# A change to a kernel

A Trainium2 kernel in Tile. Each change is traced through the code before it is run; then its result is given, and at the end why.

## The inputs

From the reference program:

~~~python
D_MODEL = 1024
BATCH = 1
SEQ = 2048
DEPTH = 1
DEC_BATCH = 8
DEC_SEQ = 16
PAST_LEN = 2048
CHUNK = 64
HEAD_DIM = 64
ATTN_WIDTH = D_MODEL // 2
N_Q_HEADS = ATTN_WIDTH // HEAD_DIM
N_KV_HEADS = 2
GROUP = N_Q_HEADS // N_KV_HEADS
KV_WIDTH = N_KV_HEADS * HEAD_DIM
WINDOW = 128
WINDOW_CHUNKS = WINDOW // CHUNK
CONV_CH = D_MODEL - ATTN_WIDTH
CONV_KERNEL = 31
D_FF = 4 * D_MODEL
PLE_DIM = 256
EPS = 1e-6
SPLITS = [ATTN_WIDTH, ATTN_WIDTH + KV_WIDTH, ATTN_WIDTH + 2 * KV_WIDTH, ATTN_WIDTH + 2 * KV_WIDTH + CONV_CH]
IN_WIDTH = ATTN_WIDTH + 2 * KV_WIDTH + 2 * CONV_CH
kernel_name = "hymba_swa_sink_conformer_stream_step"
_drawn_inputs = setup_inputs
def setup_inputs(seed: int = 0) -> dict:
    key = jax.random.key(seed)
    ks = jax.random.split(key, 32)
    f32 = jnp.float32
    def nrm(k, shape, scale):
        return jax.random.normal(k, shape, f32) * scale
    def gain(k, shape):
        return 1.0 + 0.05 * jax.random.normal(k, shape, f32)
    cache_rows = min(WINDOW, PAST_LEN)
    return {
        'x_prompt': nrm(ks[0], (BATCH, SEQ, D_MODEL), 1.0),
        'x_sample': nrm(ks[1], (DEC_BATCH, DEC_SEQ, D_MODEL), 1.0),
        'p_prompt': nrm(ks[2], (DEPTH, BATCH, SEQ, PLE_DIM), 1.0),
        'p_sample': nrm(ks[3], (DEPTH, DEC_BATCH, DEC_SEQ, PLE_DIM), 1.0),
        'cache_k': nrm(ks[4], (DEPTH, DEC_BATCH, cache_rows, N_KV_HEADS, HEAD_DIM), 1.0),
        'cache_v': nrm(ks[5], (DEPTH, DEC_BATCH, cache_rows, N_KV_HEADS, HEAD_DIM), 1.0),
        'state_conv': nrm(ks[6], (DEPTH, DEC_BATCH, CONV_KERNEL - 1, CONV_CH), 0.5),
        'norm_mix': gain(ks[7], (DEPTH, D_MODEL)),
        'w_in': nrm(ks[8], (DEPTH, D_MODEL, IN_WIDTH), D_MODEL ** -0.5),
        'sinks': nrm(ks[9], (DEPTH, N_Q_HEADS), 0.5),
        'conv_w': nrm(ks[10], (DEPTH, CONV_KERNEL, CONV_CH), CONV_KERNEL ** -0.5),
        'conv_b': nrm(ks[11], (DEPTH, CONV_CH), 0.02),
        'ln_g': gain(ks[12], (DEPTH, CONV_CH)),
        'ln_b': nrm(ks[13], (DEPTH, CONV_CH), 0.02),
        'attn_out_g': gain(ks[14], (DEPTH, ATTN_WIDTH)),
        'conv_out_g': gain(ks[15], (DEPTH, CONV_CH)),
        'w_out': nrm(ks[16], (DEPTH, D_MODEL, D_MODEL), D_MODEL ** -0.5),
        'norm_ffn': gain(ks[17], (DEPTH, D_MODEL)),
        'w_up': nrm(ks[18], (DEPTH, D_MODEL, D_FF), D_MODEL ** -0.5),
        'w_down': nrm(ks[19], (DEPTH, D_FF, D_MODEL), D_FF ** -0.5),
        'norm_ple': gain(ks[20], (DEPTH, D_MODEL)),
        'w_ple_gate': nrm(ks[21], (DEPTH, D_MODEL, D_MODEL), D_MODEL ** -0.5),
        'w_ple': nrm(ks[22], (DEPTH, PLE_DIM, D_MODEL), PLE_DIM ** -0.5),
        'final_norm': gain(ks[23], (D_MODEL,)),
    }
def setup_inputs(seed=0):
    import zlib
    import numpy as np
    out = dict(_drawn_inputs(seed))
    spreads = {}
    factors = {'sinks': 8.0, 'ln_b': 5.602, 'norm_ple': 26.329}
    for name, (base, spread) in spreads.items():
        noise = np.random.default_rng([zlib.crc32(name.encode()), seed]).standard_normal(out[name].shape)
        drawn = base * np.exp(spread * noise) if base else spread * noise
        out[name] = __import__('jax').numpy.asarray(drawn.astype(out[name].dtype))
    for name, factor in factors.items():
        out[name] = (out[name] * factor).astype(out[name].dtype)
    return out
~~~

## The kernel

This version passes the check below.

~~~python
from contextlib import ExitStack, contextmanager
import concourse.bass as bass
import concourse.tile as tile
from concourse import mybir
from concourse.bass_utils import run_bass_kernel_spmd
from concourse.masks import make_identity
F32 = mybir.dt.float32
F32R = mybir.dt.float32r
AF = mybir.ActivationFunctionType
ALU = mybir.AluOpType
AX = mybir.AxisListType
PSUM = bass.MemoryType.PSUM
DRAM = bass.MemoryType.DRAM
P = 128
D = 1024
KD = D // P
SEQ = 2048
NPT = SEQ // P
NT = NPT + 1
DB = 8
DS = 16
CC = 512
KC = 31
HALO = KC - 1
DFF = 4096
NFF = DFF // P
PLE = 256
EPS = 1e-6
ALN = 512
CH = 64
NCHUNK = SEQ // CH
CACHE = 128
SCALE = 0.125
A_BLOCKS = [[0, 1, 2], [3, 4, 5], [6, 7, 8], [9, 10, 11], [12, 13, 14], [15, 16]]
CONV_A = [([0], (3,)), ([1, 2, 3, 4], (2, 3)), ([5, 6, 7, 8], (3,))]
CONV_LATE = [([9, 10, 11, 12], (3,)), ([13, 14, 15, 16], (3,))]
A_STEPS = {1: 4, 2: 4, 3: 3, 4: 3}
B_STEPS = (2, 1)
LATE_C = 1
BEHIND = 300
B_BLOCKS = [[0, 1, 2]] + [[1 + 2 * i, 2 + 2 * i] for i in range(1, NPT // 2)]
F_BLOCKS = [[1, 2, 3, 4], [5, 6, 7, 8], [9, 10, 11, 12], [13, 14, 15], [16, 0]]
FB = 4
GRP = 4
NW, RAW, XNB = 8, 3, 4
UPB = 3
EARLY = 7
PRE, PREO = 3000, 600
NRM, NRM2 = "avaa", "vavp"
TAILC, TAILP = 26, 28
@contextmanager
def later(tc, by):
    tc.cur_priority += by
    yield
    tc.cur_priority -= by
def hymba_layer(tc, a):
    nc = tc.nc
    ctx = ExitStack()
    with ctx:
        build(ctx, tc, nc, a)
def build(ctx, tc, nc, a):
    def col(t):
        return t * P
    def y_rows(t):
        if t == 0:
            return a["y_sample"]
        return a["y_prompt"][(t - 1) * P:t * P, :]
    dram = ctx.enter_context(tc.tile_pool(name="dram", bufs=1, space=DRAM))
    H = dram.tile([P, KD, 2, NT * P], F32, name="H")
    M = [dram.tile([P, 8, P], F32, name=f"M{t}") for t in range(NT)]
    X1 = [dram.tile([P, D], F32, name=f"X1_{t}") for t in range(NT)]
    X2 = [dram.tile([P, D], F32, name=f"X2_{t}") for t in range(NT)]
    const = ctx.enter_context(tc.tile_pool(name="const", bufs=1))
    ident = const.tile([P, P], F32, name="ident")
    make_identity(nc, ident)
    mhalf = const.tile([P, 2], F32, name="mhalf")
    nc.vector.memset(mhalf, -0.5)
    ones = const.tile([P, 2], F32, name="ones")
    nc.vector.memset(ones, 1.0)
    def rstd(out, ss, inv, w=1):
        e = nc.gpsimd
        e.tensor_scalar(out, ss, inv, EPS, ALU.mult, ALU.add)
        e.tensor_tensor(out, out, mhalf[:, 0:w], ALU.pow)
    rs1 = const.tile([P, NT], F32, name="rs1")
    vec = const.tile([P, 173], F32, name="vec")
    g_mix, g_b = vec[:, 0:8], vec[:, 8:12]
    g_attn, g_conv, g_ffn, g_ple = vec[:, 20:24], vec[:, 24:28], vec[:, 28:36], vec[:, 36:44]
    sinkp, sinks = vec[:, 44:48], vec[:, 48:49]
    cw = vec[:, 49:173].rearrange("p (j c) -> p j c", c=4)
    lnr = const.tile([P, 2, CC], F32, name="lnr")
    ors = const.tile([P, NT, 2], F32, name="ors")
    nsink = const.tile([P, 5], F32, name="nsink")
    nsinkp, nsinks = nsink[:, 0:4], nsink[:, 4:5]
    def pool(stack, name, bufs=2, side="left", space=None):
        kw = dict(space=space) if space is not None else dict(side=side)
        return stack.enter_context(tc.tile_pool(name=name, bufs=bufs, reuse_waits="tile", **kw))
    def split(hi, lo, src, eng=None):
        nc.scalar.copy(hi, src)
        (eng or nc.gpsimd).tensor_tensor(lo, src, hi.bitcast(F32), ALU.subtract)
    wpool = pool(ctx, "wpool", NW)
    def weight(src, scale=None, lo_eng=None):
        raw = wpool.tile([P, D], F32, name="raw", bufs=RAW, align_bytes=ALN)
        nc.sync.dma_start(raw, src)
        w = wpool.tile([P, 2, D], F32R, name="w", align_bytes=ALN)
        if scale is None:
            split(w[:, 0], w[:, 1], raw, lo_eng)
        else:
            nc.scalar.activation(w[:, 0], raw, AF.Copy, scale=scale)
            nc.vector.scalar_tensor_tensor(w[:, 1], raw, scale, w[:, 0].bitcast(F32), ALU.mult, ALU.subtract)
        return w
    cpool = pool(ctx, "cpool")
    psc = pool(ctx, "psc", 1, space=PSUM)
    mix = ExitStack()
    upool = pool(mix, "upool", 1)
    U = [(upool if i < 2 else cpool).tile([P, 4, HALO + 512], F32, name=f"U{i}", bufs=1) for i in range(4)]
    US = upool.tile([P, 4, DB, HALO + DS], F32, name="US", bufs=1)
    nc.gpsimd.memset(U[0][:, :, 0:HALO], 0.0)
    def conv_post(accs, off, t):
        tp = psc.tile([P, CC], F32, name="c")
        for cb in range(4):
            nc.tensor.transpose(tp[:, cb * P:(cb + 1) * P], accs[cb][:, off:off + P], ident)
        st = cpool.tile([P, 6], F32, name="st")
        mv = cpool.tile([P, 2], F32, name="mv")
        nc.vector.bn_stats(st, tp)
        nc.vector.bn_aggr(mv, st)
        rs = cpool.tile([P, 1], F32, name="lrs")
        rstd(rs, mv[:, 1:2], 1.0)
        nc.vector.scalar_tensor_tensor(tp, tp, mv[:, 0:1], lnr[:, 0], ALU.subtract, ALU.mult)
        z = cpool.tile([P, CC], F32, name="z", bufs=1)
        nc.vector.scalar_tensor_tensor(z, tp, rs, lnr[:, 1], ALU.mult, ALU.add)
        nc.scalar.activation(tp, z, AF.Tanh)
        nc.vector.scalar_tensor_tensor(z, tp, 1.0, z, ALU.add, ALU.mult)
        ss = cpool.tile([P, 1], F32, name="lss")
        nc.scalar.activation(tp, z, AF.Square, accum_out=ss)
        rstd(ors[:, t, 1:2], ss, 1.0 / CC)
        zt = psc.tile([P, CC], F32, name="c")
        for cb in range(4):
            nc.tensor.transpose(zt[:, cb * P:(cb + 1) * P], z[:, cb * P:(cb + 1) * P], ident)
        zc = cpool.tile([P, 4, P], F32, name="zc", tag="z", bufs=1)
        nc.scalar.copy(zc.rearrange("p k n -> p (k n)"), zt)
        nc.sync.dma_start(M[t][:, 4:8, :], zc)
    def conv_steps(tiles, pcb):
        n = len(tiles) * P
        c0 = (tiles[0] - 1) * P
        def shape(x):
            return x[:, 0:n].rearrange("p (b s) -> p b s", b=DB) if tiles[0] == 0 else x[:, 0:n]
        tall = [cpool.tile([P, 512], F32, name="acc", bufs=4) for _ in range(4)]
        accs = [shape(x) for x in tall]
        def view(cb, j):
            if tiles[0] == 0:
                return US[:, cb, :, j:j + DS]
            return U[c0 // 512][:, cb, c0 % 512 + j:c0 % 512 + j + n]
        own = [(cb, j) for cb in range(4) if cb not in pcb for j in range(KC)]
        per = len(own) // KC
        for j in range(KC):
            for cb in pcb:
                w_, acc = cw[:, j, cb:cb + 1], accs[cb]
                if j == 0:
                    nc.gpsimd.tensor_scalar(acc, view(cb, j), w_, g_b[:, cb:cb + 1], ALU.mult, ALU.add)
                else:
                    t = shape(cpool.tile([P, 512], F32, name="tap", align_bytes=ALN))
                    nc.scalar.activation(t, view(cb, j), AF.Copy, scale=w_)
                    nc.gpsimd.tensor_tensor(acc, acc, t, ALU.add)
            for cb, i in own[j * per:(j + 1) * per]:
                w_ = cw[:, i, cb:cb + 1]
                if i == 0:
                    pacc = shape(psc.tile([P, CC], F32, name="c"))
                    nc.vector.tensor_scalar(pacc, view(cb, i), w_, g_b[:, cb:cb + 1], ALU.mult, ALU.add)
                else:
                    nc.vector.scalar_tensor_tensor(accs[cb] if i == KC - 1 else pacc, view(cb, i), w_, pacc,
                                                   ALU.mult, ALU.add)
            yield
        for i, t in enumerate(tiles):
            conv_post(tall, i * P, t)
            yield
    def steps(gen, k, *after):
        with ExitStack() as st:
            st.enter_context(later(tc, BEHIND))
            for i in after:
                st.enter_context(tc.issue_after(i.ins))
            for _ in range(k):
                next(gen, None)
    conv_a = (x for block in CONV_A for x in conv_steps(*block))
    conv_l = (x for block in CONV_LATE for x in conv_steps(*block))
    pa = ExitStack()
    apool = pool(pa, "apool", side="right")
    psa = pool(pa, "psa", space=PSUM)
    xt_q = {}
    def load_x(t):
        xt = apool.tile([P, D], F32, name="xt", bufs=3)
        nc.sync.dma_start(xt, a["x"][t])
        xt_q[t] = xt
    w_ag = [None] * 8
    def load_w_in(i, lo_eng=None):
        return weight(a["w_in"][i].rearrange("p k n -> p (k n)"), 0.5 if 6 <= i < 10 else None, lo_eng)
    def norm_tile(t, first):
        xt = xt_q.pop(t)
        xn = apool.tile([P, D], F32, name="xn", bufs=3)
        ss = apool.tile([P, 1], F32, name="ss", bufs=4)
        nc.scalar.activation(xn, xt, AF.Square, accum_out=ss)
        rs = apool.tile([P, 1], F32, name="rs", bufs=4)
        rstd(rs, ss, 1.0 / D)
        if first:
            nc.vector.tensor_scalar(xn, xt, rs, None, ALU.mult)
        else:
            nc.scalar.activation(xn, xt, AF.Copy, scale=rs)
        return xn
    def transpose_split(dst, xns, gain, ps, tag, bufs):
        n = len(xns) * P
        for k in range(KD):
            tp = ps.tile([P, 512], F32, name=tag, bufs=bufs)
            for i, xn in enumerate(xns):
                nc.tensor.transpose(tp[:, i * P:(i + 1) * P], xn[:, k * P:(k + 1) * P], ident)
            d = dst(k)
            nc.scalar.activation(d[:, 0, 0:n], tp[:, 0:n], AF.Copy, scale=gain[:, k:k + 1])
            nc.vector.scalar_tensor_tensor(d[:, 1, 0:n], tp[:, 0:n], gain[:, k:k + 1],
                                           d[:, 0, 0:n].bitcast(F32), ALU.mult, ALU.subtract)
    def proj(ps, w, act, n):
        i = 0
        for k in range(KD):
            m = act(k)
            for wp, ap_ in ((0, 0), (0, 1), (1, 0)):
                nc.tensor.matmul(ps, w(wp, k), m[:, ap_, 0:n], start=(i == 0), stop=(i == 3 * KD - 1))
                i += 1
    for t in A_BLOCKS[0]:
        load_x(t)
    nc.sync.dma_start(vec, a["vec"])
    xns0 = [norm_tile(t, True) for t in A_BLOCKS[0]]
    w_ag[0] = load_w_in(6)
    w_ag[4] = load_w_in(10, nc.vector)
    nc.sync.dma_start(lnr, a["lnr"].partition_broadcast(P))
    nc.gpsimd.tensor_scalar(lnr, lnr, 0.5, None, ALU.mult)
    nc.vector.tensor_scalar(nsink, vec[:, 44:49], -1.0, None, ALU.mult)
    for bi, tiles in enumerate(A_BLOCKS):
        n = len(tiles) * P
        for t in tiles if bi else ():
            load_x(t)
        xns = [norm_tile(t, False) for t in tiles] if bi else xns0
        hns = [apool.tile([P, 2, 2, 384], F32R, name="hn", bufs=7, align_bytes=ALN) for _ in range(KD // 2)]
        transpose_split(lambda k: hns[k // 2][:, k % 2], xns, g_mix, psa, "tr", 3)
        for k in range(0, KD, 2):
            nc.sync.dma_start(H[:, k:k + 2, :, col(tiles[0]):col(tiles[0]) + n],
                              hns[k // 2][:, :, :, 0:n].bitcast(F32))
        if bi == 0:
            for i in (1, 5, 2, 6, 3, 7):
                w_ag[i] = load_w_in(6 + i)
            usr = apool.tile([P, D], F32, name="xt", bufs=3)[:, 0:960].rearrange("p (c b r) -> p c b r", c=4, b=DB)
            nc.sync.dma_start(usr, a["state_t"])
            for cb in range(4):
                nc.scalar.copy(US[:, cb, :, 0:HALO], usr[:, cb])
        for cb in range(4):
            pa_ = psa.tile([P, 512], F32, name="mm", bufs=4)
            proj(pa_[:, 0:n], lambda wp, k: w_ag[cb][:, wp, k * P:(k + 1) * P], lambda k: hns[k // 2][:, k % 2], n)
            pg_ = psa.tile([P, 512], F32, name="mm", bufs=4)
            proj(pg_[:, 0:n], lambda wp, k: w_ag[4 + cb][:, wp, k * P:(k + 1) * P], lambda k: hns[k // 2][:, k % 2], n)
            th = apool.tile([P, 384], F32, name="tg", bufs=2)
            ta = nc.scalar.activation(th[:, 0:n], pg_[:, 0:n], AF.Tanh, scale=0.5)
            o = 0
            if tiles[0] == 0:
                glu = nc.vector.scalar_tensor_tensor(
                    US[:, cb, :, HALO:HALO + DS], th[:, 0:P].rearrange("p (b s) -> p b s", b=DB), 1.0,
                    pa_[:, 0:P].rearrange("p (b s) -> p b s", b=DB), ALU.add, ALU.mult)
                o = P
            while o < n:
                c0 = col(tiles[0]) + o - P
                w = min(n - o, 512 - c0 % 512)
                ub, c0 = U[c0 // 512], HALO + c0 % 512
                glu = nc.vector.scalar_tensor_tensor(ub[:, cb, c0:c0 + w], th[:, o:o + w], 1.0, pa_[:, o:o + w],
                                               ALU.add, ALU.mult)
                o += w
            steps(conv_a, A_STEPS.get(bi, 0), glu, ta)
        for t in tiles:
            if t in (4, 8, 12):
                nc.gpsimd.tensor_copy(U[t // 4][:, :, 0:HALO], U[t // 4 - 1][:, :, 512:512 + HALO])
    pa.close()
    pb = ExitStack()
    psmp = ExitStack()
    spool = pool(psmp, "spool", 1, side="right")
    kn = spool.tile([P, DB, DS], F32, name="kn")
    qb = spool.tile([P, DB, 2, 4, DS], F32, name="qb")
    vtn = spool.tile([P, P], F32, name="vtn")
    bpool = pool(pb, "bpool", side="right")
    psb = pool(pb, "psb", space=PSUM)
    def load_h(tiles):
        hns = []
        for k in range(KD):
            h = bpool.tile([P, 2, 384], F32R, name="hnb", bufs=8, align_bytes=ALN)
            n = len(tiles) * P
            ld = nc.sync.dma_start(h[:, :, 0:n].bitcast(F32), H[:, k, :, col(tiles[0]):col(tiles[0]) + n])
            hns.append(h)
        return hns, ld
    wq = {}
    with later(tc, -PRE):
        hns0 = load_h(B_BLOCKS[0])
        for i in (4, 5, 0, 1, 2, 3):
            wq[i] = load_w_in(i, nc.vector if i in (4, 0, 2) else None)
    VA = {}
    def softmax(pl, sps, nk, npair, negs, sk):
        mx = pl.tile([P, 4], F32, name="mx")
        g = npair // len(sps)
        for i, s in enumerate(sps):
            nc.vector.tensor_reduce(mx[:, i * g:(i + 1) * g], s, AX.X, ALU.max)
        nm = pl.tile([P, 4], F32, name="nm")
        nc.vector.scalar_tensor_tensor(nm[:, 0:npair], mx[:, 0:npair], -SCALE, negs, ALU.mult, ALU.min)
        pr_ = pl.tile([P, 4, 192], F32, name="pr")
        den = pl.tile([P, 4], F32, name="den")
        for i in range(npair):
            nc.scalar.activation(pr_[:, i, 0:nk], sps[i // g][:, i % g, :], AF.Exp,
                                 bias=nm[:, i:i + 1], scale=SCALE, accum_out=den[:, i:i + 1])
        es = pl.tile([P, 4], F32, name="es")
        nc.vector.tensor_tensor(es[:, 0:npair], nm[:, 0:npair], sk, ALU.add)
        ex = nc.scalar.activation(es[:, 0:npair], es[:, 0:npair], AF.Exp)
        nc.vector.tensor_tensor(den[:, 0:npair], den[:, 0:npair], es[:, 0:npair], ALU.add)
        rc = pl.tile([P, 4], F32, name="rc")
        return pr_, rc, (nc.vector.reciprocal(rc[:, 0:npair], den[:, 0:npair]), ex)
    def chunk_attention(c, qt, qi, kt, mta, moff):
        npv = min(c, 2) * CH
        nk = npv + CH
        k0 = P + qi * CH - npv
        sps = []
        for kv in range(2):
            s = psb.tile([P, 512], F32, name="s")
            sv = s[:, 0:384].rearrange("p (g n) -> p g n", g=2)
            for p in range(2):
                nc.tensor.matmul(sv[:, p, 0:nk],
                                 qt[kv * 64:(kv + 1) * 64, qi, 2 * p:2 * p + 2].rearrange("p j q -> p (j q)"),
                                 kt[kv * 64:(kv + 1) * 64, k0:k0 + nk], start=True, stop=True)
            sps.append(sv[:, :, 0:nk])
        pr_, rc, last = softmax(bpool, sps, nk, 4, nsinkp, sinkp)
        for i in range(4):
            pv, ri = pr_[:, i, 0:nk], rc[:, i:i + 1]
            e_ = (NRM2 if c >= TAILC else NRM)[i]
            if e_ == 'a':
                nc.scalar.activation(pv, pv, AF.Copy, scale=ri)
            else:
                (nc.gpsimd if e_ == 'p' else nc.vector).tensor_scalar(pv, pv, ri, None, ALU.mult)
        pts = []
        if npv:
            t1 = psb.tile([P, 512], F32, name="pt")
            for i in range(4):
                nc.tensor.transpose(t1[0:npv, i * P:(i + 1) * P], pr_[:, i, 0:npv], ident)
            p1 = bpool.tile([P, 4, P], F32, name="p1")
            nc.scalar.copy(p1[0:npv], t1[0:npv, :].rearrange("p (i r) -> p i r", i=4))
            pts.append((p1, VA[c - npv // CH], npv))
        t2 = psb.tile([P, 512], F32, name="pt")
        for i in range(4):
            nc.tensor.transpose(t2[0:CH, i * P:(i + 1) * P], pr_[:, i, npv:nk], ident)
        p2 = bpool.tile([P, 4, P], F32, name="p2")
        (nc.vector.tensor_copy if c >= TAILP else nc.scalar.copy)(p2[0:CH], t2[0:CH, :].rearrange("p (i r) -> p i r", i=4))
        pts.append((p2, VA[c], CH))
        o = psb.tile([P, 512], F32, name="o", bufs=1)
        for j, (pp, va, n) in enumerate(pts):
            for kv in range(2):
                nc.tensor.matmul(o[kv * 64:(kv + 1) * 64, kv * 256:(kv + 1) * 256], va[0:n, kv * 64:(kv + 1) * 64],
                                 pp[0:n, 2 * kv:2 * kv + 2].rearrange("k i r -> k (i r)"),
                                 start=(j == 0), stop=(j == len(pts) - 1))
        for kv in range(2):
            hv = slice(kv * 64, (kv + 1) * 64)
            nc.scalar.copy(mta[hv, :, moff:moff + CH],
                           o[hv, kv * 256:(kv + 1) * 256].rearrange("p (j q) -> p j q", j=4))
        return last
    mts = spool.tile([P, 4, P], F32, name="mts")
    def sample_batch(b):
        vc = bpool.tile([P, P], F32, name="vc")
        nc.sync.dma_start(vc, a["cache_vt"][:, b])
        ks = bpool.tile([P, CACHE + DS], F32, name="ks")
        nc.sync.dma_start(ks[:, 0:CACHE], a["cache_kt"][:, b])
        nc.scalar.copy(ks[:, CACHE:CACHE + DS], kn[:, b])
        tp = psb.tile([P, 512], F32, name="pt")
        nc.tensor.transpose(tp[0:DS, 0:P], vtn[:, b * DS:(b + 1) * DS], ident)
        vn = bpool.tile([P, P], F32, name="vn")
        nc.scalar.copy(vn[0:DS], tp[0:DS, 0:P])
        s = psb.tile([P, 512], F32, name="s")
        nc.tensor.matmul(s[:, 0:CACHE + DS], qb[:, b].rearrange("p v j s -> p (v j s)"), ks, start=True, stop=True)
        pr_, rc, _ = softmax(bpool, [s[:, 0:CACHE + DS].rearrange("p (g n) -> p g n", g=1)], CACHE + DS, 1,
                          nsinks, sinks)
        tp = psb.tile([P, 512], F32, name="pt")
        nc.tensor.transpose(tp[:, 0:P], pr_[:, 0, 0:CACHE], ident)
        nc.tensor.transpose(tp[0:DS, P:2 * P], pr_[:, 0, CACHE:CACHE + DS], ident)
        p1 = bpool.tile([P, 4, P], F32, name="p1")
        nc.scalar.copy(p1[:, 0, :], tp[:, 0:P])
        nc.scalar.copy(p1[0:DS, 1, :], tp[0:DS, P:2 * P])
        o = psb.tile([P, 512], F32, name="o", bufs=1)
        nc.tensor.matmul(o[:, 0:P], p1[:, 0, :], vc, start=True, stop=False)
        nc.tensor.matmul(o[:, 0:P], p1[0:DS, 1, :], vn[0:DS], start=False, stop=True)
        on = bpool.tile([P, P], F32, name="on")
        nc.vector.tensor_scalar(on, o[:, 0:P], rc[:, 0:1], None, ALU.mult)
        ot = psb.tile([P, 512], F32, name="pt")
        nc.tensor.transpose(ot[:, 0:P], on, ident)
        for kv in range(2):
            nc.scalar.copy(
                mts[kv * 64:(kv + 1) * 64, :, b * DS:(b + 1) * DS],
                ot[kv * 64:(kv + 1) * 64, kv * 64:(kv + 1) * 64].rearrange("p (j s) -> p j s", j=4))
    def attn_stat(t, mta):
        sq = psb.tile([P, 512], F32, name="pt").rearrange("p (j n) -> p j n", j=4)
        nc.scalar.activation(sq, mta, AF.Square)
        sr = bpool.tile([P, P], F32, name="sra", bufs=1)
        nc.vector.tensor_reduce(sr, sq.rearrange("p j n -> p n j"), AX.X, ALU.add)
        st = psb.tile([P, 512], F32, name="pt")
        nc.tensor.matmul(st[:, 0:1], sr, ones[:, 0:1], start=True, stop=True)
        nc.vector.tensor_scalar(ors[:, t, 0:1], st[:, 0:1], 1.0 / CC, EPS, ALU.mult, ALU.add)
        nc.gpsimd.tensor_tensor(ors[:, t, 0:1], ors[:, t, 0:1], mhalf[:, 0:1], ALU.pow)
    nc.gpsimd.memset(qb, 0.0)
    for bi, tiles in enumerate(B_BLOCKS):
        n = len(tiles) * P
        hns, ld = load_h(tiles) if bi else hns0
        o = P if tiles[0] == 0 else 0
        pos = col(tiles[0]) + o - P
        qt = bpool.tile([P, 4, 4, CH], F32, name="qt")
        kt_n = bpool.tile([P, P + 256], F32, name="kt")
        vt_n = bpool.tile([P, CH + 256], F32, name="vt")
        if pos:
            nc.scalar.copy(kt_n[:, 0:P], kt[:, 256:256 + P])
            nc.scalar.copy(vt_n[:, 0:CH], vt[:, 256:256 + CH])
        kt, vt = kt_n, vt_n
        for i in (4, 5, 0, 1, 2, 3):
            ps = psb.tile([P, 512], F32, name="mm")
            proj(ps[:, 0:n], lambda wp, k: wq[i][:, wp, k * P:(k + 1) * P], lambda k: hns[k], n)
            src = ps[:, o:n]
            if i < 4:
                dst = qt[:, :, i, :]
                src = src.rearrange("p (c q) -> p c q", q=CH)
            elif i == 4:
                dst = kt[:, P:P + 256]
            else:
                dst = vt[:, CH:CH + 256]
            nc.scalar.copy(dst, src)
            if o:
                src = ps[:, 0:P].rearrange("p (b s) -> p b s", b=DB)
                if i == 4:
                    nc.vector.tensor_copy(kn, src)
                elif i == 5:
                    nc.vector.tensor_copy(vtn, ps[:, 0:P])
                else:
                    for kv in range(2):
                        hf_ = slice(kv * 64, (kv + 1) * 64)
                        nc.vector.tensor_copy(qb[hf_, :, kv, i, :], src[hf_])
        if o:
            nc.sync.dma_start(a["new_k_sample"].rearrange("p (b s) -> p b s", b=DB), kn)
            nc.sync.dma_start(a["new_v_sample"], vtn)
        n -= o
        c0 = pos // CH
        nch = n // CH
        for c in range(max(c0 - 1, 0), c0 + nch):
            w = P if c < c0 + nch - 1 else CH
            tp = psb.tile([P, 512], F32, name="pt")
            nc.tensor.transpose(tp[0:w, 0:P], vt[:, CH + (c - c0) * CH:CH + (c - c0) * CH + w], ident)
            va = bpool.tile([P, P], F32, name="va", bufs=5)
            nc.scalar.copy(va[0:w, :], tp[0:w, 0:P])
            VA[c] = va
        if bi == len(B_BLOCKS) - 1:
            nc.sync.dma_start(a["new_v_prompt"], vt[:, CH + P:CH + 256])
            nc.sync.dma_start(a["new_k_prompt"], kt[:, 256:256 + P])
        if bi == 3:
            nc.sync.dma_start(a["new_conv_sample"], US[:, :, :, DS:DS + HALO])
            nc.sync.dma_start(a["new_conv_prompt"], U[3][:, :, 512:512 + HALO])
        for i in range(nch):
            if i % 2 == 0:
                mta = bpool.tile([P, 4, P], F32, name="mta")
            late = chunk_attention(c0 + i, qt, i, kt, mta, i % 2 * CH)
            steps(conv_a, B_STEPS[i % 2], *late)
            if i == 1:
                sample_batch(bi)
            if i % 2:
                nc.sync.dma_start(M[1 + (c0 + i) // 2][:, 0:4, :], mta)
                attn_stat(1 + (c0 + i) // 2, mta)
    nc.sync.dma_start(M[0][:, 0:4, :], mts)
    attn_stat(0, mts)
    wo = [None] * KD
    def load_wo():
        for k in range(KD):
            g = g_attn[:, k:k + 1] if k < 4 else g_conv[:, k - 4:k - 3]
            wo[k] = weight(a["w_out"][k * P:(k + 1) * P, :], g)
    with later(tc, -PREO), tc.issue_after(ld.ins):
        load_wo()
    def residual(t, nh, xt, acc, h, ss):
        xs = xt[:, nh * 512:(nh + 1) * 512]
        nc.vector.scalar_tensor_tensor(xs, acc, ors[:, t, h:h + 1], xs, ALU.mult, ALU.add)
        if h:
            nc.scalar.activation(acc, xs, AF.Square, accum_out=ss[:, nh:nh + 1])
    def c_end(t, xt, ss):
        nc.sync.dma_start(X1[t], xt)
        nc.gpsimd.tensor_tensor(ss[:, 0:1], ss[:, 0:1], ss[:, 1:2], ALU.add)
        rstd(rs1[:, t:t + 1], ss[:, 0:1], 1.0 / D)
    def c_tile(t, ps_, mt, xt, ms, acct):
        nc.sync.dma_start(mt, M[t])
        nc.sync.dma_start(xt, a["x"][t])
        for i, m in enumerate(ms):
            split(m[:, 0], m[:, 1], mt[:, 2 * i:2 * i + 2])
        ss = cpool.tile([P, 2], F32, name="oss")
        for nh in range(2):
            for h in range(2):
                ps = ps_.tile([P, 512], F32, name="acc", **acct)
                i = 0
                for k in range(4 * h, 4 * h + 4):
                    for ap_, wp in ((0, 0), (0, 1), (1, 0)):
                        nc.tensor.matmul(ps, ms[k // 2][:, ap_, k % 2, :], wo[k][:, wp, nh * 512:(nh + 1) * 512],
                                         start=(i == 0), stop=(i == 11))
                        i += 1
                residual(t, nh, xt, ps, h, ss)
        c_end(t, xt, ss)
    C_EARLY = F_BLOCKS[0] + F_BLOCKS[1] + [0]
    for i, t in enumerate(C_EARLY[:EARLY]):
        if i % 2 == 0:
            xe = upool.tile([P, 2, D], F32, name="xe", tag=f"U{i // 2 % 2}", bufs=1)
        c_tile(t, psb, upool.tile([P, 8, P], F32, name="mte", tag="US", bufs=1), xe[:, i % 2],
               [bpool.tile([P, 2, 2, P], F32R, name="mse", tag="hnb", bufs=8, align_bytes=ALN) for _ in range(4)],
               dict(tag="mm"))
    pb.close()
    mix.close()
    pfl = ExitStack()
    hpool = pool(pfl, "hpool", 1)
    pc = ExitStack()
    opool = pool(pc, "opool", side="right")
    ps2 = pool(pc, "ps2", space=PSUM)
    hfs = {}
    def mlp_front(bi, ps, tag, bufs):
        tiles = F_BLOCKS[bi]
        hf = hpool.tile([P, KD, 2, FB * P], F32R, name="hf", align_bytes=ALN)
        hfs[bi] = hf
        xns = []
        for t in tiles:
            xn = hpool.tile([P, D], F32, name="xnf", bufs=XNB)
            nc.sync.dma_start(xn, X1[t])
            nc.vector.tensor_scalar(xn, xn, rs1[:, t:t + 1], None, ALU.mult)
            xns.append(xn)
        transpose_split(lambda k: hf[:, k, :, 0:len(tiles) * P], xns, g_ffn, ps, tag, bufs)
    for t in C_EARLY[EARLY:]:
        c_tile(t, ps2, opool.tile([P, 8, P], F32, name="mt"), opool.tile([P, D], F32, name="xc"),
               [opool.tile([P, 2, 2, P], F32R, name="ms", bufs=8, align_bytes=ALN) for _ in range(4)], dict(bufs=4))
        if t == F_BLOCKS[1][-1]:
            mlp_front(0, ps2, "sp", 2)
    pc.close()
    psmp.close()
    pf = ExitStack()
    fpool = pool(pf, "fpool", side="right")
    psf = pool(pf, "psf", 4, space=PSUM)
    def up_ps(name):
        return psf.tile([P, 512], F32, name=name, tag="up", bufs=UPB)
    def c_late_front(t):
        mt = hpool.tile([P, 8, P], F32, name="mtl", tag="xnf", bufs=XNB)
        xt = hpool.tile([P, D], F32, name="xcl", tag="xnf", bufs=XNB)
        nc.sync.dma_start(mt, M[t])
        nc.sync.dma_start(xt, a["x"][t])
        ms = []
        for h in range(2):
            m = fpool.tile([P, 2, 4, P], F32R, name="msl", tag="ht", bufs=GRP + 2, align_bytes=ALN)
            split(m[:, 0], m[:, 1], mt[:, 4 * h:4 * h + 4])
            ms.append(m)
        return xt, ms
    def c_late_half(t, h, xt, ms, ss):
        pd = [psf.tile([P, 512], F32, name="accl", tag="d") for _ in range(2)]
        i = 0
        for k in range(4):
            for ap_, wp in ((0, 0), (0, 1), (1, 0)):
                for nh in range(2):
                    nc.tensor.matmul(pd[nh], ms[h][:, ap_, k, :], wo[4 * h + k][:, wp, nh * 512:(nh + 1) * 512],
                                     start=(i == 0), stop=(i == 11))
                i += 1
        for nh in range(2):
            residual(t, nh, xt, pd[nh], h, ss)
    def c_late(tiles):
        load_wo()
        for i in range(0, len(tiles), 2):
            pair = [(t, *c_late_front(t), fpool.tile([P, 2], F32, name="osl", bufs=3)) for t in tiles[i:i + 2]]
            for h in range(2):
                for t, xt, ms, ss in pair:
                    c_late_half(t, h, xt, ms, ss)
            for t, xt, ms, ss in pair:
                c_end(t, xt, ss)
    def ple_front(t):
        x2 = fpool.tile([P, D], F32, name="x2", tag="accf", bufs=FB)
        nc.sync.dma_start(x2, X2[t])
        pe = cpool.tile([P, PLE], F32, name="pe", tag="acc", bufs=4)
        nc.sync.dma_start(pe, a["pt"][t])
        xn = hpool.tile([P, D], F32, name="xng", tag="xnf", bufs=XNB)
        ss = fpool.tile([P, 1], F32, name="fss", bufs=3)
        nc.scalar.activation(xn, x2, AF.Square, accum_out=ss)
        rs = fpool.tile([P, 1], F32, name="frs", bufs=3)
        rstd(rs, ss, 1.0 / D)
        nc.vector.tensor_scalar(xn, x2, rs, None, ALU.mult)
        xg = [fpool.tile([P, D], F32R, name="xg", tag="ht", bufs=GRP + 2, align_bytes=ALN) for _ in range(2)]
        xp = cpool.tile([P, 2, PLE], F32R, name="xp", tag="tap", align_bytes=ALN)
        split(xp[:, 0], xp[:, 1], pe)
        for q, nk in ((0, 4), (4, 4)):
            tp = up_ps("tr")
            for i in range(nk):
                nc.tensor.transpose(tp[:, i * P:(i + 1) * P], xn[:, (q + i) * P:(q + i + 1) * P], ident)
            sl = slice(q * P, (q + nk) * P)
            nc.scalar.copy(xg[0][:, sl], tp[:, 0:nk * P])
            nc.vector.tensor_tensor(xg[1][:, sl], tp[:, 0:nk * P], xg[0][:, sl].bitcast(F32), ALU.subtract)
        return x2, xg, xp
    order = [t for b in F_BLOCKS for t in b]
    wg, fr = [], {}
    fn = cpool.tile([P, D], F32, name="fn", tag="U2", bufs=1)
    nc.sync.dma_start(fn, a["final_norm"].partition_broadcast(P))
    def ple_start():
        wgh = hpool.tile([P, FB, 2, D], F32R, name="wgh", tag="hf", align_bytes=ALN)
        with later(tc, -PRE):
            for k in range(KD + 2):
                src = a["w_ple_gate"][k * P:(k + 1) * P, :] if k < KD else a["w_ple"][(k - KD) * P:(k - KD + 1) * P, :]
                g = g_ple[:, k:k + 1] if k < KD else 0.5
                if k < 5 or k == KD + 1:
                    w = weight(src, g)
                else:
                    w = wgh[:, k - 5]
                    raw = wpool.tile([P, D], F32, name="raw", bufs=RAW, align_bytes=ALN)
                    nc.sync.dma_start(raw, src)
                    nc.scalar.activation(w[:, 0], raw, AF.Copy, scale=g)
                    nc.vector.scalar_tensor_tensor(w[:, 1], raw, g, w[:, 0].bitcast(F32), ALU.mult, ALU.subtract)
                wg.append(w)
        fr[0] = ple_front(order[0])
    for bi, tiles in enumerate(F_BLOCKS):
        n = len(tiles) * P
        hf = hfs.pop(bi)
        accs = []
        for t in tiles:
            acc = fpool.tile([P, D], F32, name="accf", bufs=FB)
            nc.sync.dma_start(acc, X1[t])
            accs.append(acc)
        for g in range(NFF // GRP):
            last = g == NFF // GRP - 1
            if last and bi == LATE_C:
                c_late([t for b in F_BLOCKS[bi + 1:] for t in b if t])
            hts, wds = [], []
            for f in range(g * GRP, (g + 1) * GRP):
                wu = weight(a["w_up"][f].rearrange("p k n -> p (k n)"))
                wd = weight(a["w_down"][f * P:(f + 1) * P, :], None, nc.vector if f % 4 >= len(tiles) else None)
                wds.append(wd)
                ht = fpool.tile([P, 2, FB * P], F32R, name="ht", bufs=GRP + 2, align_bytes=ALN)
                hts.append(ht)
                ps = up_ps("up")
                proj(ps[:, 0:n], lambda wp, k: wu[:, wp, k * P:(k + 1) * P], lambda k: hf[:, k], n)
                r = fpool.tile([P, 512], F32, name="relu", bufs=2)
                nc.scalar.activation(r[:, 0:n], ps[:, 0:n], AF.Relu)
                sq = nc.scalar.activation(ht[:, 0, 0:n], r[:, 0:n], AF.Square)
                nc.vector.scalar_tensor_tensor(ps[:, 0:n], ps[:, 0:n], 0.0, r[:, 0:n], ALU.max, ALU.mult)
                hs = nc.vector.tensor_tensor(ht[:, 1, 0:n], ps[:, 0:n], ht[:, 0, 0:n].bitcast(F32), ALU.subtract)
                if f % 2:
                    steps(conv_l, 1, hs, sq)
            if last:
                if bi + 1 < len(F_BLOCKS):
                    mlp_front(bi + 1, psf, "up", UPB)
                else:
                    ple_start()
            for i, t in enumerate(tiles):
                pd = [psf.tile([P, 512], F32, name="d") for _ in range(2)]
                j = 0
                for f in range(GRP):
                    for hp, wp in ((0, 0), (0, 1), (1, 0)):
                        for nh in range(2):
                            nc.tensor.matmul(pd[nh], hts[f][:, hp, i * P:(i + 1) * P],
                                             wds[f][:, wp, nh * 512:(nh + 1) * 512],
                                             start=(j == 0), stop=(j == 3 * GRP - 1))
                        j += 1
                for nh in range(2):
                    xs = accs[i][:, nh * 512:(nh + 1) * 512]
                    ad = nc.vector.tensor_tensor(xs, pd[nh], xs, ALU.add)
                steps(conv_l, 1, ad, sq)
        for i, t in enumerate(tiles):
            nc.sync.dma_start(X2[t], accs[i])
    def ple_back(t, x2, xg, xp):
        ss = fpool.tile([P, 2], F32, name="gss", bufs=2)
        rs = fpool.tile([P, 2], F32, name="grs", bufs=2)
        yt = hpool.tile([P, D], F32, name="yt", tag="xnf", bufs=XNB)
        h0, h1 = slice(0, 512), slice(512, 1024)
        for nh, ns in enumerate((h0, h1)):
            pg = psf.tile([P, 512], F32, name="pg", tag="d")
            i = 0
            for k in range(KD):
                for ap_, wp in ((0, 0), (0, 1), (1, 0)):
                    nc.tensor.matmul(pg, xg[ap_][:, k * P:(k + 1) * P], wg[k][:, wp, ns],
                                     start=(i == 0), stop=(i == 3 * KD - 1))
                    i += 1
            pq = psf.tile([P, 512], F32, name="pq", tag="d")
            i = 0
            for k in range(2):
                for ap_, wp in ((0, 0), (0, 1), (1, 0)):
                    nc.tensor.matmul(pq, xp[:, ap_, k * P:(k + 1) * P], wg[KD + k][:, wp, ns],
                                     start=(i == 0), stop=(i == 5))
                    i += 1
            th = fpool.tile([P, 512], F32, name="thg", tag="relu", bufs=2)
            nc.scalar.activation(th, pg, AF.Tanh, scale=0.5)
            nc.vector.scalar_tensor_tensor(th, th, 1.0, pq, ALU.add, ALU.mult)
            nc.vector.tensor_tensor(x2[:, ns], x2[:, ns], th, ALU.add)
            nc.scalar.activation(th, x2[:, ns], AF.Square, accum_out=ss[:, nh:nh + 1])
            if nh == 0:
                nc.gpsimd.tensor_scalar(rs[:, 0:1], ss[:, 0:1], 1.0 / D, EPS, ALU.mult, ALU.add)
                nc.gpsimd.tensor_tensor(yt[:, h0], x2[:, h0], fn[:, h0], ALU.mult)
        nc.gpsimd.tensor_scalar(rs[:, 1:2], ss[:, 1:2], 1.0 / D, rs[:, 0:1], ALU.mult, ALU.add)
        nc.gpsimd.tensor_tensor(rs[:, 1:2], rs[:, 1:2], mhalf[:, 0:1], ALU.pow)
        nc.vector.scalar_tensor_tensor(yt[:, h1], x2[:, h1], rs[:, 1:2], fn[:, h1], ALU.mult, ALU.mult)
        nc.scalar.activation(yt[:, h0], yt[:, h0], AF.Copy, scale=rs[:, 1:2])
        for ns in (h0, h1):
            nc.sync.dma_start(y_rows(t)[:, ns], yt[:, ns])
    for i, t in enumerate(order):
        if i + 1 < NT:
            fr[i + 1] = ple_front(order[i + 1])
        ple_back(t, *fr.pop(i))
    pf.close()
    pfl.close()
_OUTS = [
    ("y_prompt", (SEQ, D)),
    ("y_sample", (DB * DS, D)),
    ("new_k_prompt", (P, CACHE)),
    ("new_v_prompt", (P, CACHE)),
    ("new_conv_prompt", (P, 4, HALO)),
    ("new_k_sample", (P, DB * DS)),
    ("new_v_sample", (P, DB * DS)),
    ("new_conv_sample", (P, 4, DB, HALO)),
]
def layout_in(inputs):
    import numpy as np
    g = {k: np.asarray(v) for k, v in inputs.items()}
    c = np.ascontiguousarray
    def cols(v):
        return v.reshape(-1, P).T
    def heads(v):
        return v.reshape(2, 4, 64, -1).transpose(1, 0, 2, 3).reshape(512, -1)
    w_in, w_out, sinks = g["w_in"][0], g["w_out"][0], g["sinks"][0]
    vec = np.concatenate([
        cols(g["norm_mix"][0]), cols(g["conv_b"][0]), cols(g["ln_g"][0]), cols(g["ln_b"][0]),
        heads(g["attn_out_g"][0]).reshape(4, P).T, cols(g["conv_out_g"][0]),
        cols(g["norm_ffn"][0]), cols(g["norm_ple"][0]),
        np.repeat(sinks.reshape(4, 2).T, 64, axis=0), np.repeat(sinks, 16)[:, None],
        g["conv_w"][0].reshape(KC * 4, P).T,
    ], axis=1)
    return {
        "x": c(np.concatenate([g["x_sample"].reshape(1, P, D), g["x_prompt"].reshape(NPT, P, D)])),
        "pt": c(np.concatenate([g["p_sample"].reshape(1, P, 2, P), g["p_prompt"].reshape(NPT, P, 2, P)])
                .transpose(0, 3, 2, 1)).reshape(NT, P, PLE),
        "vec": c(vec),
        "w_in": c(np.concatenate([heads(w_in[:, 0:512].T).T, w_in[:, 512:]], axis=1)
                  .reshape(KD, P, 14, P).transpose(2, 1, 0, 3)),
        "state_t": c(g["state_conv"][0].reshape(DB, HALO, 4, P).transpose(3, 2, 0, 1)),
        "cache_kt": c(g["cache_k"][0].reshape(DB, CACHE, P).transpose(2, 0, 1)),
        "cache_vt": c(g["cache_v"][0].reshape(DB, CACHE, P).transpose(1, 0, 2)),
        "w_out": c(np.concatenate([heads(w_out[0:512]), w_out[512:]])),
        "w_up": c(g["w_up"][0].reshape(KD, P, NFF, P).transpose(2, 1, 0, 3)),
        "w_down": c(g["w_down"][0]),
        "lnr": c(np.stack([g["ln_g"][0].reshape(-1), g["ln_b"][0].reshape(-1)])),
        "w_ple_gate": c(g["w_ple_gate"][0]),
        "w_ple": c(g["w_ple"][0]),
        "final_norm": c(g["final_norm"]),
    }
def layout_out(o):
    return (
        o["y_prompt"].reshape(1, SEQ, D),
        o["y_sample"].reshape(DB, DS, D),
        o["new_k_prompt"].T.reshape(1, 1, CACHE, 2, 64),
        o["new_v_prompt"].T.reshape(1, 1, CACHE, 2, 64),
        o["new_conv_prompt"].transpose(2, 1, 0).reshape(1, 1, HALO, CC),
        o["new_k_sample"].T.reshape(1, DB, DS, 2, 64),
        o["new_v_sample"].T.reshape(1, DB, DS, 2, 64),
        o["new_conv_sample"].transpose(2, 3, 1, 0).reshape(1, DB, HALO, CC),
    )
def kernel(**inputs):
    import numpy as np
    import concourse.bacc as bacc
    nc = bacc.Bacc("TRN2", target_bir_lowering=False, num_devices=1)
    arrays, aps = {}, {}
    for name, arr in layout_in(inputs).items():
        arrays["in_" + name] = arr
        aps[name] = nc.dram_tensor("in_" + name, arr.shape, mybir.dt.from_np(arr.dtype), kind="ExternalInput").ap()
    for name, shape in _OUTS:
        aps[name] = nc.dram_tensor("out_" + name, shape, F32, kind="ExternalOutput").ap()
    with tile.TileContext(nc, schedule_with_timeline_sim=True) as tc:
        hymba_layer(tc, aps)
    r = run_bass_kernel_spmd(nc, [arrays], core_ids=[0])
    got = layout_out({name: np.asarray(r.results[0]["out_" + name]) for name, _ in _OUTS})
    return tuple(np.ascontiguousarray(v) for v in got)
~~~

## The check

Each version is built for the chip and then run in the instruction-level simulator with its race detector on. The run must end, and the outputs must be finite and agree with the reference within bounds. A version can fail by a data race, a semaphore race, a deadlock, NaN or inf, wrong values, a read of memory that it has not written, or a refusal by the build. The simulator fills memory that was never written with NaN and refuses most reads of bytes that still belong to an earlier tile. Tile gives a tile its slot at its first write; tiles of one tag take their slots in the order in which the code first writes them, while other ready work may be reordered; a deadlock over slots is found when the kernel is built.

## Change 1, to the kernel above

~~~diff
--- before.py
+++ after.py
@@ -327,37 +327,40 @@
                                  kt[kv * 64:(kv + 1) * 64, k0:k0 + nk], start=True, stop=True)
             sps.append(sv[:, :, 0:nk])
         pr_, rc, last = softmax(bpool, sps, nk, 4, nsinkp, sinkp)
+        own = bpool.tile([P, 4, CH], F32, name="own")
         for i in range(4):
-            pv, ri = pr_[:, i, 0:nk], rc[:, i:i + 1]
-            e_ = (NRM2 if c >= TAILC else NRM)[i]
-            if e_ == 'a':
-                nc.scalar.activation(pv, pv, AF.Copy, scale=ri)
-            else:
-                (nc.gpsimd if e_ == 'p' else nc.vector).tensor_scalar(pv, pv, ri, None, ALU.mult)
-        pts = []
+            ri = rc[:, i:i + 1]
+            nc.vector.tensor_scalar(own[:, i], pr_[:, i, npv:nk], ri, None, ALU.mult)
+            if npv:
+                pv = pr_[:, i, 0:npv]
+                e_ = (NRM2 if c >= TAILC else NRM)[i]
+                if e_ == 'a':
+                    nc.scalar.activation(pv, pv, AF.Copy, scale=ri)
+                else:
+                    (nc.gpsimd if e_ == 'p' else nc.vector).tensor_scalar(pv, pv, ri, None, ALU.mult)
         if npv:
             t1 = psb.tile([P, 512], F32, name="pt")
             for i in range(4):
                 nc.tensor.transpose(t1[0:npv, i * P:(i + 1) * P], pr_[:, i, 0:npv], ident)
             p1 = bpool.tile([P, 4, P], F32, name="p1")
             nc.scalar.copy(p1[0:npv], t1[0:npv, :].rearrange("p (i r) -> p i r", i=4))
-            pts.append((p1, VA[c - npv // CH], npv))
         t2 = psb.tile([P, 512], F32, name="pt")
-        for i in range(4):
-            nc.tensor.transpose(t2[0:CH, i * P:(i + 1) * P], pr_[:, i, npv:nk], ident)
-        p2 = bpool.tile([P, 4, P], F32, name="p2")
-        (nc.vector.tensor_copy if c >= TAILP else nc.scalar.copy)(p2[0:CH], t2[0:CH, :].rearrange("p (i r) -> p i r", i=4))
-        pts.append((p2, VA[c], CH))
-        o = psb.tile([P, 512], F32, name="o", bufs=1)
-        for j, (pp, va, n) in enumerate(pts):
+        for kv in range(2):
+            nc.tensor.transpose(t2[:, kv * P:(kv + 1) * P], own[:, 2 * kv:2 * kv + 2].rearrange("p i n -> p (i n)"), ident)
+        p2 = bpool.tile([P, 2, P], F32, name="p2")
+        (nc.vector.tensor_copy if c >= TAILP else nc.scalar.copy)(p2, t2[:, 0:2 * P].rearrange("p (i r) -> p i r", i=2))
+        os_ = [psb.tile([P, 512], F32, name="o", bufs=1), psb.tile([P, 512], F32, name="o2", tag="pt")]
+        for i, o in enumerate(os_):
+            for kv in range(2) if npv else ():
+                nc.tensor.matmul(o[kv * 64:(kv + 1) * 64, 0:P], VA[c - npv // CH][0:npv, kv * 64:(kv + 1) * 64],
+                                 p1[0:npv, 2 * kv + i], start=True, stop=False)
+        for i, o in enumerate(os_):
+            rows = slice(i * CH, (i + 1) * CH)
             for kv in range(2):
-                nc.tensor.matmul(o[kv * 64:(kv + 1) * 64, kv * 256:(kv + 1) * 256], va[0:n, kv * 64:(kv + 1) * 64],
-                                 pp[0:n, 2 * kv:2 * kv + 2].rearrange("k i r -> k (i r)"),
-                                 start=(j == 0), stop=(j == len(pts) - 1))
-        for kv in range(2):
-            hv = slice(kv * 64, (kv + 1) * 64)
-            nc.scalar.copy(mta[hv, :, moff:moff + CH],
-                           o[hv, kv * 256:(kv + 1) * 256].rearrange("p (j q) -> p j q", j=4))
+                nc.tensor.matmul(o[kv * 64:(kv + 1) * 64, 0:P], VA[c - i][rows, kv * 64:(kv + 1) * 64], p2[rows, kv],
+                                 start=(npv == 0), stop=True)
+        for i, o in enumerate(os_):
+            nc.scalar.copy(mta[:, 2 * i:2 * i + 2, moff:moff + CH], o[:, 0:P].rearrange("p (j q) -> p j q", j=2))
         return last
     mts = spool.tile([P, 4, P], F32, name="mts")
     def sample_batch(b):
@@ -412,6 +415,8 @@
         if pos:
             nc.scalar.copy(kt_n[:, 0:P], kt[:, 256:256 + P])
             nc.scalar.copy(vt_n[:, 0:CH], vt[:, 256:256 + CH])
+        else:
+            nc.gpsimd.memset(vt_n[:, 0:CH], 0.0)
         kt, vt = kt_n, vt_n
         for i in (4, 5, 0, 1, 2, 3):
             ps = psb.tile([P, 512], F32, name="mm")
@@ -441,7 +446,7 @@
         n -= o
         c0 = pos // CH
         nch = n // CH
-        for c in range(max(c0 - 1, 0), c0 + nch):
+        for c in range(c0 - 1, c0 + nch):
             w = P if c < c0 + nch - 1 else CH
             tp = psb.tile([P, 512], F32, name="pt")
             nc.tensor.transpose(tp[0:w, 0:P], vt[:, CH + (c - c0) * CH:CH + (c - c0) * CH + w], ident)
~~~

### Trace

1. The diff, hunk by hunk.
- Hunk 1a: new SBUF tile `own` [128, 4, 64] in `bpool`; VectorE writes the normalised columns `npv:nk` of `pr_` into it; the in-place scaling covers only `0:npv`.
- Hunk 1b: `t2` (tag `pt`) takes two 128×128 transposes of `own`; `p2` becomes [128, 2, 128].
- Hunk 1c: two PSUM outputs, `o` (tag `o`, one slot) and `o2` (tag `pt`, two slots); the matmuls are regrouped and read `VA[c - i][rows]`; two copies go into `mta`.
- Hunk 2: GpSimd memset of `vt_n[:, 0:CH]` when `pos` is 0.
- Hunk 3: the `VA` loop starts at `c0 - 1`, so `VA[-1]` is built in block 0.

2. Is every probability scaled once? `own[:, i]` gets `pr_[:, i, npv:nk]` times `ri`, and `pv = pr_[:, i, 0:npv]` is scaled in place. The ranges are disjoint and together cover `0:nk`: c=0 has npv=0, nk=64; c=1 has 64 and 128; c=31 has 128 and 192. `ri` is an SBUF [128,1] fp32 scalar. All four `own[:, i]` are written before the transposes read them.

3. Layout after the transposes. The index i of `pr_` is `sps[i // g][:, i % g]`, that is 2·kv + p. Its partitions are `(j q)` from `qt[..., 2*p:2*p+2]`, so the head slot is 2p + j. `own[:, 2*kv:2*kv+2]` flattened is [128, (p n)], contiguous, 128 columns. Transposed, the partition is p·64 + key and the column is (j q). So `p2[0:64, kv]` holds p=0 and `p2[64:128, kv]` holds p=1, both for the keys of chunk c. The copy reads `t2[:, 0:256]`, exactly the columns the two transposes wrote, on all 128 partitions.

4. Do the values match these rows? `VA[c]` is the transpose of `vt[:, CH + (c - c0)*CH : ... + w]`: rows 0:64 are chunk c and, for w=128, rows 64:128 are chunk c+1. For i=0, `VA[c][0:64]` is chunk c. For i=1, `VA[c-1][64:128]` is chunk c as well, provided `VA[c-1]` was built with w=128. `w = P if c < c0 + nch - 1 else CH` narrows only the last chunk of a block.
- Block 0: `col(0) + o - P` gives pos=0, n=384−128=256, nch=4, loop −1..3. c=0 reads `VA[-1]`, columns 0:128 of `vt`; c=3 reads `VA[3][0:64]` and `VA[2][64:128]`.
- Block 1: tiles [3,4], pos=256, c0=4, loop 3..7. `VA[3]` is rebuilt with w=128 from columns 0:128, so c=4 finds chunk 4 in rows 64:128.
- Block 7: tiles [15,16], pos=1792, c0=28; c=31 reads `VA[30][64:128]`, columns 256:320 of `vt`, the last 64 written.
Stationary and moving operands both start at partition i·64, as the tile position requires.

5. The previous chunks. `VA[c - npv // CH][0:npv]`: c=1 reads `VA[0][0:64]`, c=4 reads `VA[2][0:128]` from block 0, c=5 reads the rebuilt `VA[3]`. `p1[0:npv, 2*kv + i]` selects pair (kv, p=i), [npv, 128]. The output `os_[i][kv*64:(kv+1)*64, 0:128]` is head dimension by (j q). `mta[:, 2*i:2*i+2, ...]` receives slot 2p + j for both kv halves; the earlier code split the 256 columns (i r) into four slots in that same order. All 128 partitions × 128 columns read from each output are written.

6. Is `VA[-1]` built from written bytes? The transpose reads `vt[:, 0:128]`. Columns 64:320 come from `dst = vt[:, CH:CH + 256]`; columns 0:64 come from the new `nc.gpsimd.memset(vt_n[:, 0:CH], 0.0)`, an SBUF target and so legal on GpSimd. `vt = vt_n` names the same tile. The zero rows are never an operand, since c=0 has npv=0 and reads rows 64:128 only. The GpSimd neighbour is `memset(qb, 0.0)`, another tile.

7. Accumulation flags. The Trainium skill, "PSUM — Partial Sum Buffer", states that a starting matmul clears the written bits of the whole bank on the quadrants it writes, so two open groups in one bank and quadrant spoil each other. In each bank kv=0 writes partitions 0:64 and kv=1 writes 64:128, different quadrants. p=0 and p=1 share partitions but sit in different tiles, and two live tiles never share a bank. With npv>0 each group is start, then accumulate; with npv=0, `start=(npv == 0)` makes a single matmul. `o2` inherits a slot from transposes, but its first write always has start set.

8. Row tiles in one bank. The same page warns that TensorE writes from different row tiles into one bank collide, and program order alone does not separate them. Bank `o` receives rows 0:npv, then rows 0:64. Bank `o2` receives rows 0:npv, then rows 64:128.
- c≥2: rows 0:128 span the whole array and overlap rows 64:128, so these are not two disjoint row tiles.
- c=0: `o2` sees only rows 64:128 and `o` only rows 0:64, one row tile each.
- c=1: `o2` is started from rows 0:64 and finished from rows 64:128. The order on TensorE is o/kv0, o/kv1, o2/kv0, o2/kv1 (rows 0:64), o/kv0, o/kv1 (rows 0:64), o2/kv0, o2/kv1 (rows 64:128). The pair on `o2` partitions 0:64 is matmul 3 and matmul 7; on 64:128 it is 4 and 8. Each pair writes the same bytes, a dependency Tile tracks, with three matmuls between. Matmuls 5 and 6 occupy the same array tiles as 3 and 4. Whether Tile adds a wait for this pair is not in the printed lines; its documented handling of two TensorE instructions is queue order. This suspicion stays partly open, for one chunk of 32.

9. Slots of tag `pt`, two of them. Per chunk the order is `t1`, `t2`, `o2`. The next `t1` needs the slot of `t2`, released by the copy into `p2`. The next `t2` needs the slot of `o2`, released by the `mta` copy. `sample_batch` and `attn_stat` take `pt` only after `chunk_attention` returns. Each release precedes its reuse in code order, so no cycle forms. No tag is added: mm 2, s 2, pt 2, o 1 and `psc` 1 remain 8 banks.

10. Slots of `va`, `bufs=5`. Block 0 now fills five: −1, 0, 1, 2, 3. Block 1 starts while `VA[2]` must survive until c=4. Four slots come free after block 0 (−1, 0, 1 and the old 3). The fifth new tile, `VA[7]`, waits for `VA[2]`, which c=4 releases after its `VA` copy in code order. Blocks 2 to 7 and the earlier block 1 had this same count; it resolves because c=4 needs only `VA[2]`, `VA[3]`, `VA[4]`, and Tile may move ready work ahead. The new reads lengthen no lifetime: `VA[c-1]` is last read at c+1 anyway, except `VA[c0+2]`, read at the next block's c0 as before.

11. SBUF space. `own` adds 1024 B × 2 = 2048 B per partition. `p2` shrinks from 2048 B to 1024 B, × 2, giving back 2048 B; `sample_batch` uses `p1`, not `p2`. The net change is zero.

12. Weighing. Layout, flags, written bytes, slots and space all close. The one open item is step 8 at c=1, a possible bank conflict between row tiles 0:64 and 64:128 in `o2`, not a certain one. The riskiest new access is the accumulation into `o2` from `VA[c - i][rows]`; `os_ = [... name="o", ... name="o2", tag="pt"]` gives each concurrent row tile its own bank. The version is expected to pass, with a data race report as the main alternative.

Verdict before the run: it passes the check (chance of passing: 62 in 100).

### Result

The version failed with a data race.

~~~text
PsumBankConflict: PSUM bank conflict (core 0): PE WRITE(o2_2739) and the earlier PE WRITE(o2_2739) both use PSUM bank 4, partitions 0-31, and nothing orders them: the earlier instruction is PE instruction #1528 and engine PE is only synchronized with PE instructions through #1516. PSUM collision: two Tensor Engine matmuls from different row tiles (stationary operands at SBUF partitions 0 and 64, tiling mode 64x64) write the same PSUM bank quadrant (partitions 0-63 and 0-63) without ordering. The PE array runs different row tiles of one tiling mode concurrently; on trn2 this is NRT error 1004 (PSUM_COLLISION) at 4 or more fp32 columns per matmul and silently wrong sums at 1-2 columns.
Prior Instruction I-2742 :  PE Matmult out=[dt.float32@o2_2739_set:[[512, 64], [1, 128]]] in=[dt.float32@p1_2731_set+128:[[512, 64], [1, 128]], dt.float32@va_2622_set:[[128, 64], [1, 64]]] start_tensor_calc=True stop_tensor_calc=False tile_size=(64, 64) tile_position=(0, 0) 
Current Instruction I-2746 :  PE Matmult out=[dt.float32@o2_2739_set:[[512, 64], [1, 128]]] in=[dt.float32@p2_2736_set+16384:[[256, 64], [1, 128]], dt.float32@va_2622_set+8192:[[128, 64], [1, 64]]] start_tensor_calc=False stop_tensor_calc=True tile_size=(64, 64) tile_position=(64, 0) 
~~~

## Trying a fix

Step 8 named this pair: I-2742 (`p1`, rows 0:64) and I-2746 (`p2`, rows 64:128) at c=1, both `tile_size=(64, 64)`, in `o2_2739`. The repair gives c=1 the 128-row opening that c≥2 uses: rows 64:128 of `p1` zeroed against `VA[0]`, which has all 128 rows written.

~~~diff
--- before.py
+++ after.py
@@ -345,4 +345,6 @@
             p1 = bpool.tile([P, 4, P], F32, name="p1")
             nc.scalar.copy(p1[0:npv], t1[0:npv, :].rearrange("p (i r) -> p i r", i=4))
+            if npv < P:
+                nc.vector.memset(p1[npv:P], 0.0)
         t2 = psb.tile([P, 512], F32, name="pt")
         for kv in range(2):
@@ -353,6 +355,6 @@
         for i, o in enumerate(os_):
             for kv in range(2) if npv else ():
-                nc.tensor.matmul(o[kv * 64:(kv + 1) * 64, 0:P], VA[c - npv // CH][0:npv, kv * 64:(kv + 1) * 64],
-                                 p1[0:npv, 2 * kv + i], start=True, stop=False)
+                nc.tensor.matmul(o[kv * 64:(kv + 1) * 64, 0:P], VA[c - npv // CH][:, kv * 64:(kv + 1) * 64],
+                                 p1[:, 2 * kv + i], start=True, stop=False)
         for i, o in enumerate(os_):
             rows = slice(i * CH, (i + 1) * CH)
~~~

At c=1 the opening matmul now spans rows 0:128, so it is no longer a 64x64 tile beside the one at row 64. Finite rows of chunk 1 times zero add nothing, and no slot or byte is added. The risk is that c≥2, not yet reached, is refused for its 128-row then 64-row pair at row 64; the message limits the conflict to one tiling mode, and the earlier kernel mixed both sizes at row 0. Chance of passing: 85 in 100.

The patched version passed the check.

The passing run confirms that the pair at c=1 was the fault and that the risk named for c≥2 did not come true; the patched version was not run on a chip. The patch cures: the opening matmul, now on rows 0:128, is no longer in the closing one's tiling mode, 64x64. It gives up a half-height opening at c=1 for 64 zero rows and a memset per such chunk. `o`, widened too, had both writes at rows 0:64 already.

## Why change 1 failed

The deciding rule is in the Trainium skill, "PSUM — Partial Sum Buffer": software must synchronise TensorE writes from different row tiles of one tiling mode into one bank and quadrant. Before the change, `va[0:n, ...]` and `pp[0:n, ...]` started every such operand at partition 0.

A chip is exposed too: that page reports error 1004 from 4 columns up, and these writes have 128. Whether the three matmuls between hide the overlap is not run.

The trace in hindsight. Step 8 found the pair and counted correctly, then ended with "This suspicion stays partly open, for one chunk of 32." Step 12 ranked it as "not a certain one" and closed with `os_ = [...]`, which separates i=0 from i=1 but not the two row tiles inside `o2`.

Step 8 leaned on "a dependency Tile tracks", though between two TensorE instructions that write one tile Tile gives queue order only, and the same step noted that program order does not separate row tiles. Neither "three matmuls between" nor the array tiles that matmuls 5 and 6 share with 3 and 4 synchronises matmul 7, on rows 64:128, with matmul 3. The loops are unrolled and c=1 always runs, so one chunk sufficed for a forecast of failure. The patched version left 128 rows followed by 64 at c≥2 as they were, and passed, which bears out step 8's bullet on c≥2.

In step 10, `VA[c0+2]` is no exception: its last read is also two chunks later. The step's "lengthen no lifetime" misses `VA[30]`, last read at c=30 before and at c=31 now; no later `va` tile needs its slot.

To carry over. When a change writes one PSUM bank from matmuls whose operands start at different partitions, list the row range of every write for each trip, the short first trips included. A pair of disjoint row tiles of one tiling mode on the same bank and quadrant, with only queue order between them, counts as a conflict even if it occurs once.
